# A change to a kernel

A Trainium2 kernel in Tile. Each change is traced through the code before it is run; then its result is given, and at the end why.

## The inputs

From the reference program:

~~~python
D_MODEL = 1024
BATCH = 1
SEQ = 512
DEPTH = 2
N_MIXERS = 2
EPS = 1e-6
NEG_INF = -1e30
HG_HEADS = 8
HG_DK = 128
HG_DV = D_MODEL // HG_HEADS
HG_CHUNK = 64
NSA_HEADS = 16
NSA_KV = 4
NSA_GROUP = NSA_HEADS // NSA_KV
NSA_HD = D_MODEL // NSA_HEADS
CMP_LEN = 32
CMP_STRIDE = 16
SEL_LEN = 64
SEL_TOPK = 16
WINDOW = 512
Q_BLOCK = 32
FORCED_SCORE = 1e4
D_FF = 2816
CONV_W = 3
DEPTH_2 = 1
FFN_RES_WEIGHT = 0.5
CONV_DIM = D_MODEL
CONV_K = 3
GLA_HEADS = 4
GLA_DK = D_MODEL // 2 // GLA_HEADS
GLA_DV = D_MODEL // GLA_HEADS
GLA_QK = GLA_HEADS * GLA_DK
GLA_V = GLA_HEADS * GLA_DV
GATE_RANK = 16
GATE_TAU = 16.0
CHUNK = 64
IN_SIZES = (CONV_DIM, CONV_DIM, CONV_DIM, GLA_QK, GLA_QK, GLA_V, GATE_RANK, GLA_V, D_MODEL, D_MODEL)
IN_COLS = sum(IN_SIZES)
SPLIT_POINTS = tuple(int(s) for s in np.cumsum(IN_SIZES)[:-1])
_drawn_inputs = setup_inputs
def setup_inputs(seed=0):
    out = dict(first_inputs(seed))
    for name, value in second_inputs(seed + 1).items():
        if name != "x":
            out[name + "_2"] = value
    return out
def setup_inputs(seed=0):
    import zlib
    import numpy as np
    out = dict(_drawn_inputs(seed))
    spreads = {}
    factors = {'norm_mix': 4.277,
     'norm_ffn': 4.864,
     'hg_gnorm': 8.0,
     'nsa_cmp_pe': 4.323,
     'ffn_conv_b': 7.454,
     'norm_ffn1_g_2': 5.104,
     'norm_mix_g_2': 2.9,
     'gate_b_2': 4.664,
     'gla_norm_g_2': 96.659,
     'norm_ffn2_g_2': 36.008,
     'final_norm_g_2': 20.286}
    for name, (base, spread) in spreads.items():
        noise = np.random.default_rng([zlib.crc32(name.encode()), seed]).standard_normal(out[name].shape)
        drawn = base * np.exp(spread * noise) if base else spread * noise
        out[name] = __import__('jax').numpy.asarray(drawn.astype(out[name].dtype))
    for name, factor in factors.items():
        out[name] = (out[name] * factor).astype(out[name].dtype)
    return out
~~~

## The kernel

This version passes the check below. Parts that the changes do not touch are left out, as marked.

~~~python
import heapq
from contextlib import ExitStack
import numpy as np
import concourse.bacc as bacc
import concourse.bass as bass
import concourse.tile as tile
from concourse import mybir
from concourse.bass_utils import run_bass_kernel_spmd
from concourse.masks import make_identity
F32 = mybir.dt.float32
F32R = mybir.dt.float32r
I32 = mybir.dt.int32
AF = mybir.ActivationFunctionType
OP = mybir.AluOpType
AX = mybir.AxisListType
D = 1024
S = 512
KT = 8
DFF = 2816
FT = 22
EPS = 1e-6
HALVES = ((0, 256), (256, 512))
FULL = ((0, 512),)
# ... lines 24 to 26 left out
MARKS = None
class Task:
    def __init__(self, gen):
        self.gen = gen
        self.done = False
class Weave:
    def __init__(self):
        self.t = 0.0
        self.q = []
        self.n = 0
        self.busy = False
    def spawn(self, gen, delay=0.0):
        task = Task(gen)
        self.n += 1
        heapq.heappush(self.q, (self.t + delay, self.n, task))
        return task
    def _run(self, task):
        self.busy = True
        blocked = False
        try:
            dt = next(task.gen)
            blocked = dt is None
            self.n += 1
            heapq.heappush(self.q, (self.t + (0.3 if blocked else dt), self.n, task))
        except StopIteration:
            task.done = True
        self.busy = False
        return blocked
    def pe(self, c):
        self.t += c
        if not self.busy:
            while self.q and self.q[0][0] <= self.t:
                self._run(heapq.heappop(self.q)[2])
    def wait(self, task):
        assert not self.busy
        while not task.done:
            i = next(i for i, e in enumerate(self.q) if e[2] is task)
            self.q[i] = self.q[-1]
            self.q.pop()
            heapq.heapify(self.q)
            if self._run(task):
                i = min((e for e in self.q if e[2] is not task), key=lambda e: (e[0], e[1]))
                self.q.remove(i)
                heapq.heapify(self.q)
                self._run(i[2])
    def wait_in(self, task):
        while not task.done:
            yield None
class Builder:
    def __init__(self, tc, I, out, ctx):
        self.tc = tc
        self.nc = tc.nc
        self.I = I
        self.out = out
        self.wv = Weave()
        self.sb = ctx.enter_context(tc.tile_pool(name="sb", bufs=1))
        self.ps = ctx.enter_context(tc.tile_pool(name="ps", bufs=1, space=bass.MemoryType.PSUM))
        ctx.enter_context(tc.manual_schedule())
        self.nm = 0
    def mark(self, name):
        if MARKS is not None:
            n = self.nc.get_next_instruction_name()
            MARKS.append((int("".join(c for c in str(n) if c.isdigit())), name))
    def t(self, shape, tag, bufs=1, dt=F32):
        self.nm += 1
        return self.sb.tile(shape, dt, name=f"{tag}_{self.nm}", tag=tag, bufs=bufs)
    def big(self, tag, dt=F32):
        return self.t([128, 8, 512], tag, 1, dt)
    def w2(self, dt=F32):
        return self.t([128, 512], "w2", W2_BUFS, dt)
    def pg(self, shape=None):
        self.nm += 1
        return self.ps.tile(shape or [128, 512], F32, name=f"pg_{self.nm}", tag="g", bufs=4)
    def pa(self, i, shape=None):
        self.nm += 1
        return self.ps.tile(shape or [128, 512], F32, name=f"pa{i}_{self.nm}", tag=f"a{i}", bufs=1)
    def w_init(self, blocks):
        self.wb = blocks
        self.w_dma_i = self.w_split_i = self.w_use_i = self.w_done_i = 0
        self.w_raw = {}
        self.w_hl = {}
        self.w_task = {}
        self.w_hold = False
        self.w_held = []
    def w_dma(self):
        i = self.w_dma_i
        if i >= len(self.wb):
            return
        self.w_dma_i += 1
        ap, r0, nk, c0, ncol = self.wb[i]
        raw = self.t([128, nk, ncol], "raw", RAW_BUFS)
        src = ap[r0 * 128:(r0 + nk) * 128, c0:c0 + ncol].rearrange("(k p) m -> p k m", p=128)
        self.nc.sync.dma_start(raw, src)
        self.w_raw[i] = raw
# ... lines 121 to 127 left out
        raw = self.w_raw.pop(i)
# ... lines 129 to 140 left out
    def w_start(self):
        self.w_dma()
        self.w_dma()
        for i in range(HL_BUFS):
            self.w_task[i] = self.wv.spawn(self.w_split(i))
    def w_get(self, want):
        i = self.w_use_i
        assert self.wb[i][1:] == want[1:] and str(self.wb[i][0]) == str(want[0]), (self.wb[i], want)
        self.w_use_i += 1
        self.wv.wait(self.w_task.pop(i))
        return self.w_hl.pop(i)
    def w_done(self, delay=0.7):
        i = self.w_done_i + HL_BUFS
        self.w_done_i += 1
        if i < len(self.wb):
            if self.w_hold:
                self.w_held.append(i)
            else:
                self.w_task[i] = self.wv.spawn(self.w_split(i), delay)
    def w_release(self, n=None):
        self.w_hold = n is not None
        for i in self.w_held[:n]:
            self.w_task[i] = self.wv.spawn(self.w_split(i), 0.7)
        self.w_held = self.w_held[n:] if n else []
    def mm3(self, o, wh, wl, xh, xl, first, last):
        mm = self.nc.tensor.matmul
        mm(o, wh, xh, start=first, stop=False)
        mm(o, wh, xl, start=False, stop=False)
        mm(o, wl, xh, start=False, stop=last)
# ... lines 170 to 222 left out
    def split(self, h, l, src, engine="act"):
        if engine == "act":
            self.nc.scalar.activation(h, src, AF.Copy)
        else:
            self.nc.vector.tensor_copy(h, src)
        self.nc.vector.tensor_tensor(l, src, h.bitcast(F32), op=OP.subtract)
    def norm_new(self, double=None):
        self.n_double = double
        self.n_acc = [[self.w2() for _ in range(KT - NPE + 1)] for _ in range(1 if double is None else 2)]
    def norm_add(self, k, lo, hi):
        nc = self.nc
        for i, acc in enumerate(self.n_acc):
            sc = 1.0 if i == 0 else self.n_double[:, k:k + 1]
            x = self.x[:, k, lo:hi]
            if k == 0 or k >= NPE:
                sq = acc[0 if k == 0 else k - NPE + 1]
                nc.scalar.activation(sq[:, lo:hi], x, AF.Square, scale=sc)
            else:
                sq = self.w2()
                nc.scalar.activation(sq[:, lo:hi], x, AF.Square, scale=sc)
                nc.gpsimd.tensor_tensor(acc[0][:, lo:hi], acc[0][:, lo:hi], sq[:, lo:hi], op=OP.add)
    def norm_sum(self, lo, hi, ps, accs):
        mm = self.nc.tensor.matmul
        for j in range(lo // 128, hi // 128):
            c = slice(j * 128, j * 128 + 128)
            for i, acc in enumerate(accs):
                mm(ps[:, c], acc[:, c], self.ones, start=i == 0, stop=i == len(accs) - 1)
                self.wv.pe(0.22)
    def rstd(self, ps, lo, hi):
        nc = self.nc
        a, b = lo // 128, hi // 128
        r = self.t([128, 4], "rstd", 6)
        sums = ps.rearrange("p (j m) -> p j m", m=128)[:, a:b, 0]
        nc.scalar.activation(r[:, a:b], sums, AF.Sqrt, bias=self.eps, scale=1.0 / D)
        nc.vector.reciprocal(r[:, a:b], r[:, a:b])
        return r
    def bcast(self, ps, r, lo, hi):
        for j in range(lo // 128, hi // 128):
            self.nc.tensor.matmul(ps[:, j * 128:j * 128 + 128], r[:, j:j + 1].to_broadcast([128, 128]),
                                  self.ident, start=True, stop=True)
            self.wv.pe(0.22)
# ... lines 264 to 291 left out
        ps = self.pa(0)
# ... lines 293 to 323 left out
    def norm_tiles(self, tags):
        return self.big(tags[0], F32R), self.big(tags[1], F32R)
    def consts(self):
        nc = self.nc
        self.ident = self.t([128, 128], "ident")
        make_identity(nc, self.ident)
        self.ones = self.t([128, 128], "ones")
        nc.vector.memset(self.ones, 1.0)
        self.eps = self.t([128, 1], "eps")
        nc.vector.memset(self.eps, EPS)
    def params(self):
        I, nc = self.I, self.nc
# ... lines 336 to 365 left out
    def P(self, name, off=0, n=8):
        c = self.pcol[name] + off
        return self.PT[:, c:c + n]
# ... lines 369 to 384 left out
    def ada_cols(self, layer, j, acc, pai):
        nc = self.nc
        p = self.pa(pai, [128, 4, 128])
        for i in range(4):
            nc.tensor.transpose(p[:, i, :], acc[:, i * 128:i * 128 + 128], self.ident)
            self.wv.pe(0.11)
        c = layer * 48 + j * 4
        nc.vector.tensor_reduce(self.mod[:, c:c + 4], p, AX.X, OP.add)
        nc.vector.tensor_tensor(self.mod[:, c:c + 4], self.mod[:, c:c + 4], self.P("ada_b", c, 4), op=OP.add)
    def ada_mac(self, acc, w, k, first):
        nc = self.nc
        if first:
            nc.vector.tensor_scalar(acc, w, self.cact[:, k:k + 1], None, op0=OP.mult)
        else:
            nc.vector.scalar_tensor_tensor(acc, w, self.cact[:, k:k + 1], acc, op0=OP.mult, op1=OP.add)
    def ada_first_load(self):
        self.ada0 = []
        src = self.I["ada_w"][0].rearrange("(k p) m -> p k m", p=128)
        for i, j in enumerate((2, 3, 0, 1)):
            w = self.big(f"b{i}")
            for k in (0, 4):
                self.nc.sync.dma_start(w[:, k:k + 4], src[:, k:k + 4, j * 512:j * 512 + 512])
            self.ada0.append((j, w))
    def ada_first(self):
        self.mod = self.t([128, 96], "mod")
        for i, (j, w) in enumerate(self.ada0):
            acc = self.w2()
            for k in range(KT):
                self.ada_mac(acc, w[:, k, :], k, k == 0)
            self.ada_cols(0, j, acc, i % 2)
# ... lines 415 to 417 left out
        tiles = []
        def load():
            if todo:
                j, k = todo.pop(0)
                w = self.w2()
                self.nc.scalar.dma_start(w, src[:, k, j * 512:j * 512 + 512])
                tiles.append(w)
# ... lines 425 to 436 left out
    def m(self, layer, which, k=None):
        c = layer * 48 + which * 8
        return self.mod[:, c:c + 8]
    def gs(self, name, layer, which):
        t = self.t([128, 8], "gs", 3)
        self.nc.vector.scalar_tensor_tensor(t, self.m(layer, which), 1.0, self.P(name, layer * 8),
                                            op0=OP.add, op1=OP.mult)
        return t
    def resid(self, first_mt, scale, norm):
        nc = self.nc
        def ev(m, p, lo, hi):
            mt = first_mt + m
            x = self.x[:, mt, lo:hi]
            sc = scale if isinstance(scale, float) else scale[:, mt:mt + 1]
            if scale == 1.0 and isinstance(scale, float):
                nc.vector.tensor_tensor(x, p[:, :hi - lo], x, op=OP.add)
            else:
                nc.vector.scalar_tensor_tensor(x, p[:, :hi - lo], sc, x, op0=OP.mult, op1=OP.add)
            if norm:
                self.norm_add(mt, lo, hi)
# ... lines 457 to 467 left out
        def ev(m, p, lo, hi):
            base(m, p, lo, hi)
            if m == 1:
                after_half(lo, hi)
        jobs[-1] = (b, ev)
        self.fm(X, jobs, halves=True, last_delay=W_DELAY)
    def norm_to(self, gs, sh=None, double=None, tags=("hTh", "hTl")):
        st = {}
        def begin():
            self.norm_new(double)
            st["X"], after, st["tasks"] = self.next_norm(gs, sh, tags)
            return after
        return begin, st
    def next_norm(self, gs, sh=None, tags=("hTh", "hTl")):
        X = self.norm_tiles(tags)
        tasks = []
        def after(lo, hi):
            prev = tasks[-1] if tasks else None
            tasks.append(self.wv.spawn(self.norm_half(X, lo, hi, gs, sh, prev)))
        return X, after, tasks
# ... lines 488 to 508 left out
    def hg_core(self, pair, v, o, B, done, gated, gain):
# ... lines 510 to 518 left out
        def scores(s, a, m):
            p = self.pa(a, [128, 4, 128])
            for c in range(4):
                cc = slice(c * 128, c * 128 + 128)
                mm(p[:, c, :], s["k"][:, cc], s["q"][:, cc], start=True, stop=True)
                self.wv.pe(0.22)
            nc.vector.copy_predicated(ch(s["sc"]), self.hg_mask[m], p)
# ... lines 526 to 535 left out
        while m < 128:
# ... lines 537 to 539 left out
            for a, s in enumerate(st):
                nb = 512 // (2 * m)
                T = s["T"].rearrange("p (b h) -> p b h", h=2)
# ... lines 543 to 556 left out
        for a, s in enumerate(st):
# ... lines 558 to 570 left out
            S_ = self.w2().rearrange("p (c d) -> p c d", d=128)
# ... lines 572 to 610 left out
    def hgrn(self, X, waits):
# ... lines 612 to 616 left out
        B = [self.big("b2"), self.big("b3")]
        def ev_v(i):
            def ev(t, p):
                nc.scalar.activation(v[:, t, i * 256:i * 256 + 256], p[:, :256], AF.Copy)
            return ev
        done, gated = set(), set()
        gain = self.P("hg_gnorm", 0, 1)
        tasks = []
        sl = lambda i: B[i // 8][:, i % 8, :]
        def pair_qf(pair, first=False):
            if pair >= 2:
                self.wv.wait(tasks[pair - 2])
            base = (pair % 2) * 6
            def ev_q(m, p, lo, hi):
                nc.scalar.activation(sl(base + m * 3)[:, lo:hi], p[:, :hi - lo], AF.Copy)
            def ev_f(m, p, lo, hi):
                h = pair * 2 + m
                f, k = sl(base + m * 3 + 2)[:, lo:hi], sl(base + m * 3 + 1)[:, lo:hi]
                nc.scalar.activation(f, p[:, :hi - lo], AF.Sigmoid)
                nc.scalar.activation(k, p[:, :hi - lo], AF.Sigmoid, scale=-1.0)
                nc.vector.tensor_scalar(f, f, self.lb1[:, h:h + 1], self.lb[:, h:h + 1], op0=OP.mult, op1=OP.add)
                nc.vector.tensor_scalar(k, k, self.lb1[:, h:h + 1], None, op0=OP.mult)
# ... lines 639 to 641 left out
            def core():
                if prev is not None:
                    yield from self.wv.wait_in(prev)
                yield from self.hg_core(pair, v, o, B, done, gated, gain)
            tasks.append(self.wv.spawn(core(), 1.0))
        self.hg_v = False
        pair_qf(0, True)
# ... lines 649 to 657 left out
        def ev_g(i):
            def ev(m, p, lo, hi):
                h = i * 2 + m
                if h in done:
                    s_ = self.w2()
                    nc.scalar.activation(s_, p, AF.Silu)
                    nc.vector.scalar_tensor_tensor(o[:, h, :], o[:, h, :], gain, s_, op0=OP.mult, op1=OP.mult)
                else:
                    gated.add(h)
                    nc.scalar.activation(o[:, h, :], p, AF.Silu)
            return ev
# ... lines 669 to 677 left out
    ROUNDS = ((0, 6), (6, 14), (14, 22))
    def ffn_blocks(self, up, down):
        out = []
        for a, b in self.ROUNDS:
            for t in range(a, b, 2):
                out += [(up, 0, 8, t * 128, 256), (up, 0, 8, DFF + t * 128, 256)]
            out += [(down, a, b - a, i * 256, 256) for i in range(4)]
        return out
    def ffn(self, X, waits, up, down, scale, after, conv=None):
# ... lines 687 to 689 left out
        for r, (a, b) in enumerate(self.ROUNDS):
            self.mark('  up%d' % r)
            mh, ml = self.big("b0", F32R), self.big("b1", F32R)
            for t in range(a, b, 2):
                act = {}
                edge = {}
                def ev_a(m, p, lo, hi):
# ... lines 697 to 706 left out
                    c = act[m, 1]
                    w = lambda j: cw[:, j * FT + f:j * FT + f + 1]
                    nc.scalar.activation(c[:, lo:hi], p[:, :n], AF.Identity, scale=w(2), bias=cb[:, f:f + 1])
                    for j, d in ((1, 1), (0, 2)):
                        nc.vector.scalar_tensor_tensor(c[:, lo + d:hi], p[:, :n - d], w(j), c[:, lo + d:hi],
                                                       op0=OP.mult, op1=OP.add)
                    if lo:
# ... lines 714 to 716 left out
                        nc.vector.scalar_tensor_tensor(c[:, lo:lo + 1], e[:, 1:2], w(1), c[:, lo:lo + 1],
                                                       op0=OP.mult, op1=OP.add)
                    elif hi < S:
                        edge[m] = self.t([128, 2], "edge", 2)
                        nc.vector.tensor_copy(edge[m], p[:, n - 2:n])
                    nc.scalar.activation(s_[:, lo:hi], c[:, lo:hi], AF.Silu)
                def ev_v(m, p, lo, hi):
                    s_ = act[m, 0]
                    f = t - a + m
                    nc.vector.tensor_tensor(s_[:, lo:hi], s_[:, lo:hi], p[:, :hi - lo], op=OP.mult)
                    self.split(mh[:, f, lo:hi], ml[:, f, lo:hi], s_[:, lo:hi])
# ... lines 728 to 735 left out
    NSA_COLS = (1792, 2304, 2560, 1024, 1280, 1536, 2048, 0, 256, 512, 768)
    def nsa_tables(self):
        nc = self.nc
        self.E = self.w2()
        nc.gpsimd.iota(self.E, pattern=[[-1, 512]], base=384, channel_multiplier=1,
                       allow_small_or_imprecise_dtypes=True)
        nc.gpsimd.affine_select(self.E, self.E, pattern=[[-1, 512]], compare_op=OP.is_ge, fill=1e33,
                                base=384, channel_multiplier=1)
        self.Ec = self.t([128, 4, 32], "Ec")
        nc.gpsimd.iota(self.Ec, pattern=[[128, 4], [-16, 32]], base=0, channel_multiplier=1,
                       allow_small_or_imprecise_dtypes=True)
        nc.vector.tensor_scalar(self.Ec, self.Ec, -15.5, None, op0=OP.add)
        nc.gpsimd.affine_select(self.Ec, self.Ec, pattern=[[128, 4], [-16, 32]], compare_op=OP.is_ge,
                                fill=1e33, base=-31, channel_multiplier=1)
        self.hm = self.t([128, 4], "hm")
# ... lines 751 to 754 left out
        nc.vector.memset(self.tm0, 1.0)
        nc.gpsimd.affine_select(self.tm0, self.tm0, pattern=[[0, 1]], compare_op=OP.is_ge, fill=0.0,
                                base=-31, channel_multiplier=1)
        self.zero = self.t([128, 1], "zero")
        nc.vector.memset(self.zero, 0.0)
        I = self.I
        self.cw1, self.cw2, self.cpe = [], [], []
        small = self.w2()
        for c in range(2):
# ... lines 764 to 773 left out
            pp = self.pa(c)
            nc.tensor.transpose(pp[:64, :32], pe, self.ident[:32, :32])
            pt = self.t([128, 32], f"cpe_{c}")
            nc.vector.tensor_copy(pt[0:64], pp[:64, :32])
            nc.scalar.activation(pt[64:128], pp[:64, :32], AF.Copy)
            self.cw1.append(w1)
            self.cw2.append(w2)
            self.cpe.append(pt)
    def nsa_compress(self, U, kcp, vcr):
        nc, mm = self.nc, self.nc.tensor.matmul
        for c in range(2):
            p = self.pa(0)
# ... lines 786 to 801 left out
            if c == 0:
                mm(p2[:64, :128], self.cw2[0], hid, start=True, stop=True)
                self.wv.pe(0.22)
                nc.scalar.activation(kcp[0:64], p2[:64, :128], AF.Copy)
                nc.scalar.activation(kcp[64:128], p2[:64, :128], AF.Copy)
            else:
                for g in range(4):
                    mm(p2[:, g * 64:g * 64 + 64], hid[:64, g * 128:g * 128 + 128], self.cw2[1], start=True, stop=True)
                    self.wv.pe(0.43)
                pv = p2[:, :256].rearrange("p (g d) -> p g d", g=4)
                nc.scalar.activation(vcr[:, :, 0:64], pv, AF.Copy)
                nc.vector.tensor_tensor(vcr[:, :, 64:128], pv, vcr[:, :, 0:64].bitcast(F32), op=OP.subtract)
    def nsa(self, X, waits):
        nc, mm, wv = self.nc, self.nc.tensor.matmul, self.wv
        w = self.I["nsa_w_in"][0]
        blk = lambda c: (w, 0, 8, c, 48 if c == 2560 else 256)
        slope = [2.0 ** (-8.0 * (h + 1) / 16) for h in range(16)]
        V = self.t([128, 2, 4, 4, 128], "b0", 1, F32R)
        K = self.t([128, 2, 4, 512], "b1", 1, F32R)
        Q = self.big("b2")
        U = self.t([128, 2, 4, 512], "b3")
# ... lines 823 to 825 left out
        def ev_v(br):
            def ev(t, p):
                pv = p[:, :256].rearrange("p (g d) -> p g d", g=4)
                nc.scalar.activation(V[:, br, t, :, 0:64], pv, AF.Copy)
                nc.vector.tensor_tensor(V[:, br, t, :, 64:128], pv, V[:, br, t, :, 0:64].bitcast(F32),
                                        op=OP.subtract)
            return ev
        def ev_gate(m, p, lo, hi):
            gf = self.w2()
            nc.scalar.activation(gf[:48], p[:48], AF.Sigmoid)
            pt = self.pa(0)
            for t in range(4):
                nc.tensor.transpose(pt[:, t * 48:t * 48 + 48], gf[:48, t * 128:t * 128 + 128], self.ident[:48, :48])
                wv.pe(0.11)
            nc.vector.tensor_copy(gt.rearrange("p t c -> p (t c)"), pt[:, :192])
            g0 = gt[:, 0].rearrange("p (h c) -> p h c", c=3)[:, :, 0]
            nc.vector.tensor_scalar(g0, g0, self.tm0, None, op0=OP.mult)
        def ev_c(c):
            def ev(m, p, lo, hi):
                pv = p.rearrange("p (n l) -> p n l", l=16)
                for e in range(2):
                    r = slice(e * 64, e * 64 + 64)
                    g = m * 2 + e
                    uv = U[:, c, g].rearrange("p (n l) -> p n l", l=16)
                    pe = self.cpe[c][r]
                    nc.vector.tensor_tensor(uv[0:64], pv[r], pe[:, None, 0:16].to_broadcast([64, 32, 16]), op=OP.add)
                    nc.vector.tensor_tensor(uv[64:128, 0:31], pv[r, 1:32],
                                            pe[:, None, 16:32].to_broadcast([64, 31, 16]), op=OP.add)
            return ev
        def ev_k(br):
            def ev(m, p, lo, hi):
                e0, e1 = m * 2, m * 2 + 1
                tmp = self.w2(F32R)
                nc.scalar.activation(K[0:64, br, e0], p[0:64], AF.Copy)
                nc.vector.tensor_tensor(K[64:128, br, e0], p[0:64], K[0:64, br, e0].bitcast(F32), op=OP.subtract)
                nc.scalar.activation(tmp[64:128], p[64:128], AF.Copy)
                nc.vector.tensor_tensor(K[64:128, br, e1], p[64:128], tmp[64:128].bitcast(F32), op=OP.subtract)
                nc.vector.tensor_copy(K[0:64, br, e1], tmp[64:128])
            return ev
        nc.gpsimd.memset(U[64:128, :, :, 496:512], 0.0)
        self.tm(X, [(blk(1792), ev_v(0)), (blk(2304), ev_v(1))], halves=True, waits=waits)
        self.fm(X, [(blk(2560), ev_gate)])
        self.fm(X, [(blk(1024), ev_c(0))])
        self.fm(X, [(blk(1280), ev_c(1))])
        comp = wv.spawn(self.nsa_compress(U, kcp, vcr), 1.5)
        self.fm(X, [(blk(1536), ev_k(0))])
        self.fm(X, [(blk(2048), ev_k(1))])
        cmpT = {}
        def cmp_probs(g):
            bias = self.w2()
            bv = bias.rearrange("p (t h n) -> p t h n", t=4, h=4)
            for i in range(4):
                nc.gpsimd.tensor_scalar(bv[:, :, i], self.Ec, slope[g * 4 + i], 0.0, op0=OP.mult, op1=OP.add)
            z = self.w2()
            z3 = z.rearrange("p (a n) -> p a n", n=32)
            zv = z.rearrange("p (t h n) -> p t h n", t=4, h=4)
            for e in range(2):
                p = self.pa(e)
                r = slice(e * 64, e * 64 + 64)
                pv_ = p[:, :256].rearrange("p (t h n) -> p t h n", t=4, h=2)
                for t in range(4):
                    for i in range(2):
                        mm(pv_[:, t, i], Q[r, g * 2 + i, t * 128:t * 128 + 128], kcp[r, g * 32:g * 32 + 32],
                           start=True, stop=True)
                        wv.pe(0.06)
                nc.vector.tensor_tensor(zv[:, :, e::2], pv_, bv[:, :, e::2], op=OP.add)
            mn = self.t([128, 16], "cst", 4)
            nc.vector.tensor_reduce(mn, z3, AX.X, OP.min)
            yield 1.0
            nc.vector.tensor_tensor(z3, z3, mn[:, :, None].to_broadcast([128, 16, 32]), op=OP.subtract)
            nc.scalar.activation(z, z, AF.Exp, scale=-1.0)
            yield 1.5
            se = self.t([128, 16], "cst", 4)
            nc.vector.tensor_reduce(se, z3, AX.X, OP.add)
            nc.vector.reciprocal(se, se)
            gv = gt.rearrange("p t (h c) -> p t h c", c=3)[:, :, g * 4:g * 4 + 4, 0]
            sv = se.rearrange("p (t h) -> p t h", t=4)
            nc.vector.tensor_tensor(sv, sv, gv, op=OP.mult)
            yield 0.5
            nc.vector.tensor_tensor(z3, z3, se[:, :, None].to_broadcast([128, 16, 32]), op=OP.mult)
            yield 1.0
            p = self.pa(1)
            for t in range(4):
                nc.tensor.transpose(p[:, t * 128:t * 128 + 128], z[:, t * 128:t * 128 + 128], self.ident)
                wv.pe(0.11)
            cmpT[g] = self.w2()
            nc.scalar.activation(cmpT[g], p, AF.Copy)
        qA, qB, qslots = {}, {}, []
        def pack(h):
            A, B_ = qslots[h % 6]
            r = slice((h % 2) * 64, (h % 2) * 64 + 64)
            o = slice(64 - (h % 2) * 64, 128 - (h % 2) * 64)
            src = Q[r, h // 2, :]
            nc.scalar.activation(A[r], src, AF.Copy)
            nc.gpsimd.tensor_copy(A[o], A[r])
            nc.vector.tensor_tensor(B_[r], src, A[r].bitcast(F32), op=OP.subtract)
            nc.gpsimd.tensor_copy(B_[o], B_[r])
            qA[h], qB[h] = A, B_
        NTc = self.t([128, 2, 512], "hmask")
        def bias_of(h):
            nc.gpsimd.tensor_scalar(NTc[:, h % 2, :], self.E, slope[h], 0.0, op0=OP.mult, op1=OP.add)
        def packs():
            for h in range(4):
                pack(h)
                if h < 2:
                    bias_of(h)
                yield 1.5
        units = [(h, br) for h in range(16) for br in range(2)]
        n_units = len(units)
        scr, P_, stat, po = [], {}, {}, {}
        def qk(u):
            h, br = units[u]
            g = h // 4
            mn = self.t([128, 4], "mn", 3)
            se = self.t([128, 4], "se", 3)
            zs = scr[u % 3]
            p01 = None
            for t in range(4):
                n = t * 128 + 128
                np_ = max(n, 256)
                if t == 0:
                    p01 = self.pg()
                    p = p01[:, 0:256]
                elif t == 1:
                    p = p01[:, 256:512]
                else:
                    p = self.pg()
                tk = slice(t * 128, t * 128 + 128)
                mm(p[:, :np_], qA[h][:, tk], K[:, br, g, :np_], start=True, stop=False)
                mm(p[:, :np_], qB[h][:, tk], K[:, br, g, :np_], start=False, stop=True)
                wv.pe(np_ * 0.00085)
                z = zs[t]
                nc.vector.tensor_tensor_reduce(z, p[:, :n], NTc[:, h % 2, 384 - 128 * t:512], 1.0, 3e38,
                                               op0=OP.add, op1=OP.min, accum_out=mn[:, t:t + 1])
                nc.scalar.activation(z, z, AF.Exp, scale=-1.0, bias=mn[:, t:t + 1], accum_out=se[:, t:t + 1])
            stat[u] = se
        def scale(u):
            h, br = units[u]
            se = stat.pop(u)
            f = self.t([128, 4], "pf", 3)
            nc.vector.reciprocal(f, se)
            nc.vector.tensor_tensor(f, f, gt[:, :, h * 3 + 1 + br], op=OP.mult)
            for t in range(4):
                z = scr[u % 3][t]
                nc.gpsimd.tensor_scalar(z, z, f[:, t:t + 1], self.zero, op0=OP.mult, op1=OP.add)
        PTA, PTB = [], []
        def tr(u):
            pa = scr[u % 3]
            b = u % 2
            pA = self.pa(0, [128, 2, 256])
            for t in range(2):
                for j in range(t + 1):
                    nc.tensor.transpose(pA[:, j, t * 128:t * 128 + 128], pa[t][:, j * 128:j * 128 + 128], self.ident)
                    wv.pe(0.11)
            h_, l_ = PTA[b]
            for (j, c) in ((0, slice(0, 256)), (1, slice(128, 256))):
                nc.scalar.activation(h_[:, j, c], pA[:, j, c], AF.Copy)
                nc.vector.tensor_tensor(l_[:, j, c], pA[:, j, c], h_[:, j, c].bitcast(F32), op=OP.subtract)
            h_, l_ = PTB[b]
            for jj in range(2):
                pB = self.pa(1 + jj, [128, 2, 256])
                for j in (jj * 2, jj * 2 + 1):
                    for t in range(2 if j < 3 else 1):
                        tt = 2 + t if j < 3 else 3
                        nc.tensor.transpose(pB[:, j % 2, (tt - 2) * 128:(tt - 2) * 128 + 128],
                                            pa[tt][:, j * 128:j * 128 + 128], self.ident)
                        wv.pe(0.11)
                if jj == 0:
                    nc.scalar.activation(h_[:, 0:2], pB, AF.Copy)
                    nc.vector.tensor_tensor(l_[:, 0:2], pB, h_[:, 0:2].bitcast(F32), op=OP.subtract)
                else:
                    for (j, c) in ((2, slice(0, 256)), (3, slice(128, 256))):
                        nc.scalar.activation(h_[:, j, c], pB[:, j - 2, c], AF.Copy)
                        nc.vector.tensor_tensor(l_[:, j, c], pB[:, j - 2, c], h_[:, j, c].bitcast(F32),
                                                op=OP.subtract)
        cmpP, cmpV = {}, {}
        def cmp_split(g):
            ph, pl = self.w2(F32R), self.w2(F32R)
            self.split(ph, pl, cmpT.pop(g))
            vp = self.t([128, 4, 128], "w2", W2_BUFS, F32R)
            nc.gpsimd.tensor_tensor(vp, vcr[:, g, None, :].to_broadcast([128, 4, 128]).bitcast(F32),
                                    self.hm[:, :, None].to_broadcast([128, 4, 128]), op=OP.mult)
            cmpP[g], cmpV[g] = (ph, pl), vp
        def pv(u):
            h, br = units[u]
            g, b = h // 4, u % 2
            if br == 0:
                po[h] = self.pa(3) if h % 2 == 0 else self.pg()
            p = po[h]
            for X_, lo, nj in ((PTA[b], 0, 2), (PTB[b], 256, 4)):
                for j in range(nj):
                    vv = V[:, br, j, g, :]
                    for i in range(2):
                        mm(p[:, lo:lo + 256], vv, X_[i][:, j, :], start=br == 0 and lo == 0 and j == 0 and i == 0,
                           stop=False)
                    wv.pe(0.22)
            if br == 1:
                ph, pl = cmpP[g]
                vv = cmpV[g][:, h % 4, :]
                mm(p, vv, ph, start=False, stop=False)
                mm(p, vv, pl, start=False, stop=True)
                wv.pe(0.43)
                r = slice((h % 2) * 64, (h % 2) * 64 + 64)
                tmp = self.w2()
                nc.scalar.activation(tmp[64:128], p[0:64], AF.Copy)
                nc.vector.tensor_tensor(Q[r, h // 2, :], tmp[64:128], p[64:128], op=OP.add)
                del po[h]
        def ev_q(i):
            def ev(m, p, lo, hi):
                nc.scalar.activation(Q[:, i * 2 + m, :], p, AF.Copy, scale=-0.125)
                if i == 3 and m == 0:
                    qk(0)
            return ev
        side = []
        for i in range(4):
            self.w_hold = i >= 2
            if i == 3:
                for task in side:
                    wv.wait(task)
                for tag in ("wh", "wl"):
                    scr.append(self.t([128, 2048], tag, HL_BUFS))
                cuts = ((0, 128), (128, 384), (384, 768), (768, 1280))
                a, b = scr
                scr[:] = [[a[:, x:y] for x, y in cuts], [b[:, x:y] for x, y in cuts],
                          [a[:, 1280 + x:1280 + y] for x, y in cuts[:3]] + [b[:, 1280:1792]]]
            self.fm(X, [(blk(i * 256), ev_q(i))])
            if i == 1:
                wv.wait(comp)
                b3 = self.big("b3", F32R)
                qslots += [(b3[:, j * 2, :], b3[:, j * 2 + 1, :]) for j in range(4)]
                side.append(wv.spawn(packs(), 0.5))
                side.append(wv.spawn(cmp_probs(0), 0.5))
                side.append(wv.spawn(cmp_probs(1), 4.0))
            elif i > 1:
                side.append(wv.spawn(cmp_probs(i), 0.5))
        self.w_release(1)
        self.mark('nsa-att')
        ra, rb = self.big("hTh", F32R), self.big("hTl", F32R)
        for b in range(2):
            PTB.append([ra[:, (b * 2 + i) * 2:(b * 2 + i) * 2 + 2, :].rearrange("p a (j t) -> p (a j) t", j=2)
                        for i in range(2)])
            PTA.append([rb[:, b * 2 + i, :].rearrange("p (j t) -> p j t", j=2) for i in range(2)])
            for i in range(2):
                nc.gpsimd.memset(PTA[b][i][:, 1, 0:128].bitcast(F32), 0.0)
                nc.gpsimd.memset(PTB[b][i][:, 3, 0:128].bitcast(F32), 0.0)
        qslots += [(rb[:, 4 + j * 2, :], rb[:, 5 + j * 2, :]) for j in range(2)]
        scale(0)
        qk(1)
        tr(0)
        scale(1)
        qk(2)
        wv.wait(side[-1])
        cmp_split(0)
        for u in range(n_units):
            h, br = units[u]
            if u + 2 < n_units:
                scale(u + 2)
            if u + 3 < n_units:
                if br == 0 and h + 2 < 16:
                    bias_of(h + 2)
                qk(u + 3)
            pv(u)
            if h % 4 == 0 and br == 0 and h:
                cmp_split(h // 4)
            if u + 1 < n_units:
                tr(u + 1)
            if br == 0 and h + 4 < 16:
                pack(h + 4)
        self.w_release()
# ... lines 1095 to 1098 left out
    HY = dict(cb=0, cc=1024, cu=2048, q=3072, k=3584, v=4096, lr=5120, r=5136, ga=6160, gb=7184)
    def hy_blocks(self):
        I = self.I
        w = I["w_in_2"][0]
        sec = lambda n, c=256: (w, 0, 8, n, c)
        H = self.HY
        out = [sec(H["v"] + i * 256) for i in range(4)]
# ... lines 1106 to 1118 left out
    def gla_consts(self):
        nc = self.nc
        self.gcont = self.t([128, 1024], "hmask")
        f = self.w2()[:, :128]
        nc.gpsimd.memset(f, 1.0)
        nc.gpsimd.affine_select(f, f, pattern=[[1, 128]], compare_op=OP.is_ge, fill=0.0, base=0,
                                channel_multiplier=-1)
        nc.gpsimd.memset(f[0:64, 64:128], 0.0)
        self.gm = []
        for i in range(2):
            m = self.gcont[:, 768 + i * 128:896 + i * 128].bitcast(I32)
            if i == 1:
                nc.gpsimd.memset(f, 0.0)
                nc.gpsimd.memset(f[0:64, 64:128], 1.0)
            nc.vector.tensor_copy(m, f)
            self.gm.append(m[:, None, :].to_broadcast([128, 4, 128]))
        self.one = self.t([128, 1], "one")
        nc.vector.memset(self.one, 1.0)
# ... lines 1137 to 1141 left out
    def gla_core(self, h, q, k, glr, v, o):
        nc, mm, wv = self.nc, self.nc.tensor.matmul, self.wv
        c8 = lambda ap: ap.rearrange("p (c t) -> p c t", t=64)
        c4 = lambda ap: ap.rearrange("p (c t) -> p c t", t=128)
        p = self.pa(0)
        mm(p, self.gwu[:16, h * 128:h * 128 + 128], glr[:16], start=True, stop=True)
# ... lines 1148 to 1158 left out
        E1, E2 = z, self.w2()
        nc.vector.tensor_tensor(c8(E2), c8(b), c8(b)[:, :, 31:32].to_broadcast([128, 8, 64]), op=OP.subtract)
        nc.scalar.activation(E1, E2, AF.Exp)
        nc.scalar.activation(E2, E2, AF.Exp, scale=-1.0)
# ... lines 1163 to 1168 left out
        nc.vector.tensor_copy(bl, c8(b)[:, :, 63])
        nc.vector.tensor_tensor(c8(b), bl[:, :, None].to_broadcast([128, 8, 64]), c8(b), op=OP.subtract)
        nc.scalar.activation(b, b, AF.Exp)
        dec = self.t([128, 8], "dec", 2)
# ... lines 1173 to 1176 left out
        sc = eb
        nc.gpsimd.memset(sc, 0.0)
        for i, (ks, qs) in enumerate(((E2, E1), (k, q))):
            p = self.pa(i, [128, 4, 128])
            for c in range(4):
                cc = slice(c * 128, c * 128 + 128)
                mm(p[:, c, :], ks[:, cc], qs[:, cc], start=True, stop=True)
                wv.pe(0.22)
# ... lines 1185 to 1194 left out
        for c in range(3):
            nc.tensor.transpose(pt[:, c * 128:c * 128 + 128], k[:, c * 128:c * 128 + 128], self.ident)
            wv.pe(0.11)
        kt = E2
        nc.scalar.activation(kt[:, :384], pt[:, :384], AF.Copy)
        yield 1.0
        St = self.gcont[:, :768].rearrange("p (c d) -> p c d", d=256)
        for c in range(3):
            if c == 0:
                pk = self.pa(1)
            elif c == 2:
                pk = self.pa(0)
            pp = pk[:, (c % 2) * 256:(c % 2) * 256 + 256]
# ... lines 1208 to 1215 left out
        for dv in range(2):
            po = self.pa(2 + dv)
            vc = slice(h * 256 + dv * 128, h * 256 + dv * 128 + 128)
            for c in range(4):
                cc = slice(c * 128, c * 128 + 128)
                mm(po[:, cc], v[:, c, vc], sc[:, cc], start=True, stop=c == 0)
                wv.pe(0.22)
                if c:
                    mm(po[:, cc], St[:, c - 1, dv * 128:dv * 128 + 128], q[:, cc], start=False, stop=True)
                    wv.pe(0.22)
            nc.scalar.activation(o[:, h * 2 + dv, :], po, AF.Copy)
            nc.scalar.activation(sqs[dv], po, AF.Square)
        yield 1.5
        pr = self.pa(1)
        for j in range(4):
            cc = slice(j * 128, j * 128 + 128)
            mm(pr[:, cc], sqs[0][:, cc], self.ones, start=True, stop=False)
            mm(pr[:, cc], sqs[1][:, cc], self.ones, start=False, stop=True)
# ... lines 1234 to 1245 left out
    def hybrid(self, X, waits, after):
        nc, mm, wv = self.nc, self.nc.tensor.matmul, self.wv
        H = self.HY
        w = self.I["w_in_2"][0]
        blk = lambda c, n=256: (w, 0, 8, c, n)
        v = self.t([128, 4, 1024], "b0")
        o = self.big("b1")
        qk = self.big("b2")
        R = self.big("b3")
        def ev_v(i):
            def ev(t, p):
                nc.scalar.activation(v[:, t, i * 256:i * 256 + 256], p[:, :256], AF.Copy)
            return ev
        self.tm(X, [(blk(H["v"] + i * 256), ev_v(i)) for i in range(2)], halves=True, waits=waits)
# ... lines 1260 to 1262 left out
        def ev_lr(m, p, lo, hi):
            nc.scalar.activation(glr[:16], p[:16], AF.Copy)
        self.fm(X, [(blk(H["lr"], 16), ev_lr)])
        def ev_cp(slot, sc):
            def ev(m, p, lo, hi):
                nc.scalar.activation(qk[:, slot + m, :], p, AF.Copy, scale=sc)
            return ev
        for i in range(2):
            self.fm(X, [(blk(H["q"] + i * 256), ev_cp(i * 2, 128 ** -0.5))])
            self.fm(X, [(blk(H["k"] + i * 256), ev_cp(4 + i * 2, 1.0))])
        def cores():
            for h in range(4):
                yield from self.gla_core(h, qk[:, h, :], qk[:, 4 + h, :], glr, v, o)
        self.mark('hy-r')
        core = wv.spawn(cores(), 1.0)
        def ev_r(i):
            def ev(m, p, lo, hi):
                nc.scalar.activation(R[:, i * 2 + m, :], p, AF.Silu)
            return ev
# ... lines 1282 to 1284 left out
        G = o
        for k in range(KT):
            nc.gpsimd.tensor_tensor(G[:, k, :], G[:, k, :], R[:, k, :], op=OP.mult)
        self.mark('hy-conv')
        ch, cl = self.big("b0", F32R), self.big("b2", F32R)
        cw = lambda j, f: self.P("conv_w_2", j * 8 + f, 1)
        for i in range(4):
            u = {}
            def ev_cc(m, p, lo, hi):
                u[m] = self.w2()
                nc.scalar.activation(u[m], p, AF.Copy)
            def ev_cu(m, p, lo, hi):
                f = i * 2 + m
                nc.vector.tensor_tensor(u[m], u[m], p, op=OP.mult)
                y = self.w2()
                nc.scalar.activation(y, u[m], AF.Copy, scale=cw(2, f))
                for j, d in ((1, 1), (0, 2)):
                    nc.vector.scalar_tensor_tensor(y[:, d:], u[m][:, :S - d], cw(j, f), y[:, d:],
                                                   op0=OP.mult, op1=OP.add)
                u[m] = y
            def ev_cb(m, p, lo, hi):
                f = i * 2 + m
                nc.vector.tensor_tensor(u[m], u[m], p, op=OP.mult)
                self.split(ch[:, f, :], cl[:, f, :], u[m])
# ... lines 1309 to 1313 left out
            def ev_ga(m, p, lo, hi):
                nc.scalar.activation(M1[:, i * 2 + m, :], p, AF.Sigmoid)
            def ev_c(m, p, lo, hi):
                f = i * 2 + m
                nc.vector.tensor_tensor(M1[:, f, :], M1[:, f, :], p, op=OP.mult)
# ... lines 1319 to 1321 left out
        SB = self.big("b0")
        for i in range(4):
            def ev_gb(m, p, lo, hi):
                nc.scalar.activation(SB[:, i * 2 + m, :], p, AF.Sigmoid)
# ... lines 1326 to 1332 left out
            def ev_g(m, p, lo, hi):
                f = i * 2 + m
                t = self.w2()
                nc.vector.tensor_tensor(t, SB[:, f, :], p, op=OP.mult)
                nc.vector.tensor_tensor(t, t, M1[:, f, :], op=OP.add)
                self.split(mh[:, f, :], ml[:, f, :], t)
# ... lines 1339 to 1344 left out
        ps = self.pa(0)
# ... lines 1346 to 1363 left out
    def blocks(self):
        I = self.I
# ... lines 1366 to 1382 left out
    def conv_ffn(self, X, waits, layer, after):
        I = self.I
        cw = self.P("ffn_conv_w", layer * 66, 66)
        cb = self.P("ffn_conv_b", layer * 22, 22)
        self.ffn(X, waits, I["ffn_w_up"][layer], I["ffn_w_down"][layer], self.m(layer, 5), after, (cw, cb))
    def load_x(self):
        nc = self.nc
        xt = self.t([128, 4, 1024], "hTh")
        src = self.I["x"][0].rearrange("(j p) d -> p j d", p=128)
        nc.sync.dma_start(xt, src)
        self.x = self.big("x")
        self.norm_new()
        return xt
    def x_in(self, xt):
        nc = self.nc
        for k in range(KT):
            p = self.pg([128, 4, 128])
            for j in range(4):
                nc.tensor.transpose(p[:, j, :], xt[:, j, k * 128:k * 128 + 128], self.ident)
            nc.vector.tensor_copy(self.x[:, k, :], p.rearrange("p j t -> p (j t)"))
            self.norm_add(k, 0, 512)
    def dump(self):
        nc = self.nc
        ot = self.t([128, 4, 1024], "hTl")
        for k in range(KT):
            p = self.pg([128, 4, 128])
            for j in range(4):
                nc.tensor.transpose(p[:, j, :], self.x[:, k, j * 128:j * 128 + 128], self.ident)
            nc.vector.tensor_copy(ot[:, :, k * 128:k * 128 + 128], p)
        nc.sync.dma_start(self.out[0].rearrange("(j p) d -> p j d", p=128), ot)
    def build(self, stop=99):
        nc, wv = self.nc, self.wv
# ... lines 1415 to 1425 left out
        X, after, tasks = self.next_norm(self.gs("norm_mix", 0, 1), self.m(0, 0))
# ... lines 1427 to 1440 left out
        def begin1():
            wv.wait(t1)
            b1, self.st1 = self.norm_to(self.gs("norm_mix", 1, 1), self.m(1, 0))
            return b1()
# ... lines 1445 to 1453 left out
        I = self.I
        def begin2():
            gg = self.t([128, 8], "gs", 3)
            nc.vector.tensor_tensor(gg, self.P("final_norm"), self.P("norm_ffn1_g_2"), op=OP.mult)
            b2, self.st2 = self.norm_to(gg, double=self.P("final_norm"))
            return b2()
# ... lines 1460 to 1478 left out
        def begin_out():
            self.norm_new()
            ot = self.t([128, 4, 1024], "hTh")
            def after(lo, hi):
                tasks.append(wv.spawn(self.final_half(lo, hi, ot)))
            return after
# ... lines 1485 to 1487 left out
def build(tc, I, out, stop=99):
    with ExitStack() as ctx:
        Builder(tc, I, out, ctx).build(stop)
def kernel(**inputs):
    arrays = {n: np.ascontiguousarray(np.asarray(a)) for n, a in inputs.items()}
    nc = bacc.Bacc("TRN2", target_bir_lowering=False, num_devices=1)
    I = {}
    feed = {}
    for n, a in arrays.items():
        I[n] = nc.dram_tensor(f"in_{n}_dram", a.shape, mybir.dt.from_np(a.dtype), kind="ExternalInput").ap()
        feed[f"in_{n}_dram"] = a
    out = nc.dram_tensor("out_0_dram", arrays["x"].shape, F32, kind="ExternalOutput").ap()
# ... lines 1500 to 1504 left out
~~~

## The check

Each version is built for the chip and then run in the instruction-level simulator with its race detector on. The run must end, and the outputs must be finite and agree with the reference within bounds. A version can fail by a data race, a semaphore race, a deadlock, NaN or inf, wrong values, a read of memory that it has not written, or a refusal by the build. The simulator fills memory that was never written with NaN and refuses most reads of bytes that still belong to an earlier tile. Tile gives a tile its slot at its first write; tiles of one tag take their slots in the order in which the code first writes them, while other ready work may be reordered; a deadlock over slots is found when the kernel is built.

## Change 1, to the kernel above

~~~diff
--- before.py
+++ after.py
@@ -917,9 +917,9 @@
             o = slice(64 - (h % 2) * 64, 128 - (h % 2) * 64)
             src = Q[r, h // 2, :]
             nc.scalar.activation(A[r], src, AF.Copy)
-            nc.gpsimd.tensor_copy(A[o], A[r])
+            nc.gpsimd.tensor_scalar(A[o], A[r].bitcast(F32), 1.0, 0.0, op0=OP.mult, op1=OP.add)
             nc.vector.tensor_tensor(B_[r], src, A[r].bitcast(F32), op=OP.subtract)
-            nc.gpsimd.tensor_copy(B_[o], B_[r])
+            nc.gpsimd.tensor_scalar(B_[o], B_[r].bitcast(F32), 1.0, 0.0, op0=OP.mult, op1=OP.add)
             qA[h], qB[h] = A, B_
         NTc = self.t([128, 2, 512], "hmask")
         def bias_of(h):
@@ -939,23 +939,22 @@
             mn = self.t([128, 4], "mn", 3)
             se = self.t([128, 4], "se", 3)
             zs = scr[u % 3]
-            p01 = None
+            ps = []
             for t in range(4):
-                n = t * 128 + 128
-                np_ = max(n, 256)
-                if t == 0:
-                    p01 = self.pg()
-                    p = p01[:, 0:256]
-                elif t == 1:
-                    p = p01[:, 256:512]
+                np_ = max(t * 128 + 128, 256)
+                if t == 1:
+                    p = ps[0][:, 256:512]
                 else:
                     p = self.pg()
+                ps.append(p)
                 tk = slice(t * 128, t * 128 + 128)
                 mm(p[:, :np_], qA[h][:, tk], K[:, br, g, :np_], start=True, stop=False)
                 mm(p[:, :np_], qB[h][:, tk], K[:, br, g, :np_], start=False, stop=True)
                 wv.pe(np_ * 0.00085)
+            for t in range(4):
+                n = t * 128 + 128
                 z = zs[t]
-                nc.vector.tensor_tensor_reduce(z, p[:, :n], NTc[:, h % 2, 384 - 128 * t:512], 1.0, 3e38,
+                nc.vector.tensor_tensor_reduce(z, ps[t][:, :n], NTc[:, h % 2, 384 - 128 * t:512], 1.0, 3e38,
                                                op0=OP.add, op1=OP.min, accum_out=mn[:, t:t + 1])
                 nc.scalar.activation(z, z, AF.Exp, scale=-1.0, bias=mn[:, t:t + 1], accum_out=se[:, t:t + 1])
             stat[u] = se
@@ -972,32 +971,20 @@
         def tr(u):
             pa = scr[u % 3]
             b = u % 2
-            pA = self.pa(0, [128, 2, 256])
+            pA, pB = ptr[0], ptr[1:]
             for t in range(2):
                 for j in range(t + 1):
                     nc.tensor.transpose(pA[:, j, t * 128:t * 128 + 128], pa[t][:, j * 128:j * 128 + 128], self.ident)
                     wv.pe(0.11)
-            h_, l_ = PTA[b]
-            for (j, c) in ((0, slice(0, 256)), (1, slice(128, 256))):
-                nc.scalar.activation(h_[:, j, c], pA[:, j, c], AF.Copy)
-                nc.vector.tensor_tensor(l_[:, j, c], pA[:, j, c], h_[:, j, c].bitcast(F32), op=OP.subtract)
-            h_, l_ = PTB[b]
-            for jj in range(2):
-                pB = self.pa(1 + jj, [128, 2, 256])
-                for j in (jj * 2, jj * 2 + 1):
-                    for t in range(2 if j < 3 else 1):
-                        tt = 2 + t if j < 3 else 3
-                        nc.tensor.transpose(pB[:, j % 2, (tt - 2) * 128:(tt - 2) * 128 + 128],
-                                            pa[tt][:, j * 128:j * 128 + 128], self.ident)
-                        wv.pe(0.11)
-                if jj == 0:
-                    nc.scalar.activation(h_[:, 0:2], pB, AF.Copy)
-                    nc.vector.tensor_tensor(l_[:, 0:2], pB, h_[:, 0:2].bitcast(F32), op=OP.subtract)
-                else:
-                    for (j, c) in ((2, slice(0, 256)), (3, slice(128, 256))):
-                        nc.scalar.activation(h_[:, j, c], pB[:, j - 2, c], AF.Copy)
-                        nc.vector.tensor_tensor(l_[:, j, c], pB[:, j - 2, c], h_[:, j, c].bitcast(F32),
-                                                op=OP.subtract)
+            for j in range(4):
+                for t in range(2 if j < 3 else 1):
+                    tt = 2 + t if j < 3 else 3
+                    nc.tensor.transpose(pB[j // 2][:, j % 2, (tt - 2) * 128:(tt - 2) * 128 + 128],
+                                        pa[tt][:, j * 128:j * 128 + 128], self.ident)
+                    wv.pe(0.11)
+            for p, (h_, l_), j in ((pA, PTA[b], 0), (pB[0], PTB[b], 0), (pB[1], PTB[b], 2)):
+                nc.scalar.activation(h_[:, j:j + 2], p, AF.Copy)
+                nc.vector.tensor_tensor(l_[:, j:j + 2], p, h_[:, j:j + 2].bitcast(F32), op=OP.subtract)
         cmpP, cmpV = {}, {}
         def cmp_split(g):
             ph, pl = self.w2(F32R), self.w2(F32R)
@@ -1065,9 +1052,9 @@
             PTB.append([ra[:, (b * 2 + i) * 2:(b * 2 + i) * 2 + 2, :].rearrange("p a (j t) -> p (a j) t", j=2)
                         for i in range(2)])
             PTA.append([rb[:, b * 2 + i, :].rearrange("p (j t) -> p j t", j=2) for i in range(2)])
-            for i in range(2):
-                nc.gpsimd.memset(PTA[b][i][:, 1, 0:128].bitcast(F32), 0.0)
-                nc.gpsimd.memset(PTB[b][i][:, 3, 0:128].bitcast(F32), 0.0)
+        ptr = [self.pa(i, [128, 2, 256]) for i in range(3)]
+        for i in (0, 2):
+            nc.vector.memset(ptr[i][:, 1, 0:128], 0.0)
         qslots += [(rb[:, 4 + j * 2, :], rb[:, 5 + j * 2, :]) for j in range(2)]
         scale(0)
         qk(1)
~~~

### Trace

1. The hunks, in order.
 - `pack`: the two `nc.gpsimd.tensor_copy` lines become `nc.gpsimd.tensor_scalar` with 1.0 and 0.0, reading `A[r]` and `B_[r]` through an F32 bitcast. Buffers are the `qslots` halves (tags "b3", "hTl"), SBUF only.
 - `qk`: the matmuls of all four `t` now come first, collected in `ps`; the reduce and Exp run in a second loop. PSUM tag "g" (4 slots), three tiles per call.
 - `tr`: the per-call tiles `self.pa(0, ...)` and `self.pa(1 + jj, ...)` go; fixed tiles `ptr[0..2]` are used instead. Ten transposes come first, then three copy/subtract pairs over whole [128, 2, 256] tiles.
 - Set-up: the gpsimd memsets of `PTA`/`PTB` zero blocks go; `ptr` is made once from tags a0, a1, a2 (one slot each), and `nc.vector.memset` zeroes `[:, 1, 0:128]` of `ptr[0]` and `ptr[2]`.

2. `pack`. Is the new op legal on its engine? Operands are SBUF slices, 64 partitions in and the other 64 out, the same bytes the copies moved. `bias_of` already issues a gpsimd `tensor_scalar` with float scalars, mult and add. The value is x*1+0, and the input has already been written as F32R. `A[r]` is written by the Copy above it and `B_[r]` by the subtract above it. Tile orders both from the access history. Nothing wrong here.

3. `qk`, slots of tag "g". One call now holds three tiles at once: t=0 and 1 share `ps[0]` (columns 0:256 and 256:512), t=2 and t=3 have their own. With an odd head's `po[h] = self.pg()` open, that is 3+1=4 of 4. Trace u=2 of the main loop (h=1, br=0): `qk(5)` takes three, then `pv(2)` takes a `pg`; next, `qk(6)` needs three. These come free when the reduces of `qk(5)` finish, and those reduces depend only on earlier matmuls and `NTc`. `po[1]` ends in `pv(3)`, which `qk(6)` does not need to have passed, as 4-1=3. It fits exactly.

4. `qk`, shared bank. The t=1 matmul with `start=True` clears bits over the whole bank, as the Trainium skill says of a zero region. By then the t=0 group is finished (`start=False, stop=True` came before it), and cleared bits leave data intact. The reduce of t=0 then reads `ps[0][:, :128]` correctly. `qk(0)` is called inside `ev_q` of the last `fm`, whose own tiles of tag "g" are in lines left out; the peak there cannot be fully counted, and nothing is rested on it.

5. `tr`, values. `ptr[0][:, 1, 0:128]` is written only by the memset: transposes write `[:, 0, 0:128]`, `[:, 0, 128:256]`, `[:, 1, 128:256]`. For j=3, tt=3 writes `ptr[2][:, 1, 128:256]`, so `[:, 1, 0:128]` keeps its zero there. `ptr[1]` gets all four blocks (j=0,1; tt=2,3). The transposes clear bits but not bytes outside their output. Thus the whole-tile copies read written bytes, and the zero blocks of `PTA[b][i][:, 1, 0:128]` and `PTB[b][i][:, 3, 0:128]` come from zero. Shapes agree: `h_[:, 0:2]` and `h_[:, 2:4]` are [128, 2, 256]. VectorE takes one PSUM input per subtract. Values would be correct if the tiles stayed theirs throughout.

6. Who else uses tags a0, a1, a2 while `ptr` lives? `ptr` is first written at the memsets (a0, a2) and last read in `tr(31)`, called at u=30. `pv` uses `self.pa(3)` or `pg`, so it does not collide. `cmp_probs` uses `p = self.pa(e)` for e=0,1 and later `p = self.pa(1)`. `cmp_probs(0)`, `(1)` and `(2)` are finished before the last `fm`, by `for task in side: wv.wait(task)` at i==3. But `cmp_probs(3)` is spawned after the i==3 `fm`, by `side.append(wv.spawn(cmp_probs(i), 0.5))`. Does it start before or after the memsets?

7. The clock by hand. Let T be the time at that spawn; the task is queued for T+0.5. Between it and the memsets stand `self.w_release(1)` (which only spawns), `mark`, `big` calls, views and the `ptr` line. None calls `wv.pe`, and tasks run only from `pe` or `wait`. So the memsets are emitted first. Then `scale(0)` has no `pe`. `qk(1)` advances 256*0.00085=0.2176, again 0.2176 (0.435), then 384*0.00085=0.3264 (0.762). At 0.762 ≥ 0.5, the queue is popped and `cmp_probs(3)` runs its first segment, unless other queued tasks shift that point slightly; in any case `wv.wait(side[-1])` forces it before the main loop, while `tr(1)` through `tr(31)` are still to come.

8. What its first segment does. For e=0, it makes a new tile on tag a0 and writes it with `mm(pv_[:, t, i], ...)`. The tag has `bufs=1`, and its slot went to `ptr[0]` at the earlier memset. The new tile may take the slot only when `ptr[0]` is released, and a release depends on all accessors of the tile. Those include the transposes of `tr(0)` to `tr(31)` and the copies after them, all emitted later.

9. Could the later work go ahead of the waiting matmul? The builder runs under `tc.manual_schedule()`, and matmuls and transposes share TensorE, whose queue, as the Trainium skill states, keeps matmuls in program order (only weight loads are pulled ahead). The `cmp_probs(3)` matmul stands before the transposes of `tr(0)`. Even with free reordering there is a data cycle: `cmp_split(3)` at u=24 pops `cmpT[3]`, which comes from the tiles blocked here; `pv(25)` (h=12, br=1) needs it. `pv(28)` takes `po[14]` from `self.pa(3)`, whose slot `po[12]` holds until the copy and the add after the last matmuls of `pv(25)`, which need `cmpT[3]`; `pv(28)` reads `PTA[0]`, which `tr(30)` overwrites; so `tr(30)` waits for `pv(28)`, which waits for `cmpT[3]`, which waits for `ptr[0]`'s release, which waits for `tr(30)`. The cycle closes on either account.

10. The a1 tag adds a second instance. `ptr[1]` is not memset; its first write is in `tr(0)`. The e=1 tile of `cmp_probs(3)` takes a1 before that and is released by its add. Its third tile, `p = self.pa(1)`, comes after yields of 1.0+1.5+0.5+1.0=4.0, later than `tr(0)` (`qk(1)` totals 1.197 and the ten transposes 1.1). So it waits for `ptr[1]` in the same way. In the code before the change, each `tr` took fresh tiles that ended with that call, so an interleaved `cmp_probs` could alternate with them.

11. Weighing. The `pack`, `qk` and value changes hold on the printed lines, with the unseen `fm` peak left aside. The slot cycle on a0 follows from fixed emission order, not from timing, and is met when slots are assigned, before any value exists. The forecast is a deadlock over the PSUM slots, found at build.

Verdict before the run: it deadlocks (chance of passing: 4 in 100).

### Result

The version deadlocked.

~~~text
DeadlockException: Deadlock detected!
Tile raw_998_7736 (needed by I-7737, InstDMACopy from kernel.py::119) is waiting for a slot of tag 'raw' of pool 'sb' (bufs=2); all of that tag's slots are held by raw_921_7259, raw_941_7406.
Tile pa0_973_7582 (needed by I-7583, InstMatmult from kernel.py::888) is waiting for a slot of tag 'a0' of pool 'ps' (bufs=1); all of that tag's slots are held by pa0_963_7554.
If the tiles on a line above must be live at the same time, raise bufs= for their tag or give some of them another tag.
  line 1487, in kernel: with tile.TileContext(nc) as tc:
~~~

## Trying a fix

Steps 7 to 9 found this. `pa0_963_7554` is `ptr[0]`; `pa0_973_7582` is the e=0 tile of `cmp_probs(3)`, started inside `qk(1)` after its third matmul pair. Step 10's a1 case needs the same cure: finish that task before `ptr` exists. The `raw` line is likely downstream.

~~~diff
--- before.py
+++ after.py
@@ -1053,4 +1053,5 @@
                         for i in range(2)])
             PTA.append([rb[:, b * 2 + i, :].rearrange("p (j t) -> p j t", j=2) for i in range(2)])
+        wv.wait(side[-1])
         ptr = [self.pa(i, [128, 2, 256]) for i in range(3)]
         for i in (0, 2):
@@ -1062,5 +1063,4 @@
         scale(1)
         qk(2)
-        wv.wait(side[-1])
         cmp_split(0)
         for u in range(n_units):
~~~

All accesses of `cmp_probs(3)` to a0 and a1 now precede the first writes of `ptr`, and no printed code takes a0, a1 or a2 again until `tr(31)` has been emitted. The task needs the same "w2" and "cst" tiles as before, only earlier. `qk` still fits tag "g" at 3+1=4. What remains open is a hidden background user of these tags, the `raw` line having a cause of its own, or a value fault around the memset zero blocks that the deadlock hid. Chance of passing: 85 in 100.

The patched version passed the check.

The pass confirms that finishing `cmp_probs(3)` before the memsets removes the deadlock, and that the `raw` line had no separate cause; the patched version was not run on a chip. The patch cures the fault and keeps every hunk of the change. It gives up the interleaving of that task with `qk(1)`, `tr(0)` and `qk(2)`. Fresh tiles in each `tr` call would also free the slots between calls, but the blocks that the whole-tile copies read as zero would have to be zeroed in every call; no run tried that. No run tested a hunk alone.

## Why change 1 failed

The rule, from the code and the message: a tag with `bufs=1` cannot serve a new tile between the first write and the last use of the tile that holds its slot. Before the change nothing held a0 or a1 across calls: each `tr` took its own tiles, last read by that call's copies and subtracts, so `cmp_probs(3)` could take the slots between calls.

On a chip. The build stops while the instructions are being ordered, so no program exists and nothing reaches a chip.

The trace in hindsight. Steps 6 to 9 decided it and hold: the span of `ptr`, the spawn of `cmp_probs(3)`, its start at 0.762 and the wait on a0. Recounted: `qk(1)` totals 1.197, `tr` has 3+7=10 transposes, and `cmp_split(3)` falls at u=24. Step 10's second wait, on a1, was not run separately; the patched version removes both waits together. Step 3 says that the reduces of `qk(5)` depend only on earlier matmuls and `NTc`; they also write `scr[2]`, so they wait for the transposes of `tr(2)` that read it. Those are emitted earlier, so the count of slots stands. Step 4 left the `fm` peak of tag "g" open, as its lines are left out; the patched version keeps that `qk` order and builds. Its pass also bears out, in the simulator, the values of steps 2 and 5 and the fit of step 3.

To carry over. When per-call PSUM tiles become tiles held across a loop on one-slot tags, list every other user of those tags, including a spawned task that has not finished, and check that each ends before the held tile's first write or starts after its last use.
